# A change to a kernel

A Trainium2 kernel in raw Bass. Each change is traced through the code before it is run; then its result is given, and at the end why.

## The inputs

From the reference program:

~~~python
D_MODEL = 1024
BATCH = 1
SEQ = 512
DEPTH = 2
DEC_BATCH = 8
DEC_SEQ = 4
PAST_LEN = 256
PAGE_SIZE = 128
N_EVEN = (DEPTH + 1) // 2
N_ODD = DEPTH // 2
RET_HEADS = 4
RET_DK = 128
RET_DV = 128
RET_CHUNK = 128
RET_THETA = 10000.0
SG_GROUPS = 4
SG_CH = 128
SG_CHUNK = 128
RET_W = RET_HEADS * RET_DK
SG_W = SG_GROUPS * SG_CH
EVEN_IN = 4 * RET_W + 2 * SG_W
EVEN_OUT = RET_HEADS * RET_DV + SG_W
NSA_HEADS = 16
NSA_KV = 4
HEAD_DIM = D_MODEL // NSA_HEADS
NSA_REP = NSA_HEADS // NSA_KV
NSA_Q_W = NSA_HEADS * HEAD_DIM
NSA_KV_W = 6 * NSA_KV * HEAD_DIM
ODD_IN = NSA_Q_W + NSA_KV_W + 3 * NSA_HEADS
CMP_LEN = 32
CMP_STRIDE = 16
SEL_BLK = 64
SEL_TOPK = 16
SEL_QBLK = 64
WINDOW = 512
WIN_BLK = 128
ROPE_DIM = HEAD_DIM // 4
ROPE_THETA = 500000.0
ATTN_SCALE = HEAD_DIM ** -0.5
D_FF = ((8 * D_MODEL // 3 + 127) // 128) * 128
CONV_W = 3
EPS = 1e-6
NEG = -1e30
FORCE = 1e9
kernel_name = 'retnet_gmlp_nsa_convffn_hybrid_step'
~~~

The reference program's inputs, by name, type and shape:

~~~text
x_prompt: float32 [1, 512, 1024]
x_sample: float32 [8, 4, 1024]
state_ret: float32 [1, 8, 4, 128, 128]
cache_cmp: float32 [1, 20, 128, 2, 4, 64]
cache_sel: float32 [1, 20, 128, 2, 4, 64]
state_win: float32 [1, 8, 256, 2, 4, 64]
state_ffn: float32 [2, 8, 2, 5632]
page_table: int32 [8, 2]
norm_mix_pre: float32 [2, 1024]
norm_mix_post: float32 [2, 1024]
norm_ffn_pre: float32 [2, 1024]
norm_ffn_post: float32 [2, 1024]
e_w_in: float32 [1, 1024, 3072]
e_w_out: float32 [1, 1024, 1024]
e_sg_ln_g: float32 [1, 512]
e_sg_ln_b: float32 [1, 512]
e_sg_w: float32 [1, 4, 128, 128]
e_sg_b: float32 [1, 4, 128]
o_w_in: float32 [1, 1024, 2608]
o_w_out: float32 [1, 1024, 1024]
o_pe_k: float32 [1, 32, 64]
o_pe_v: float32 [1, 32, 64]
o_phi_k: float32 [1, 32, 64, 64]
o_phi_v: float32 [1, 32, 64, 64]
f_w_in: float32 [2, 1024, 5632]
f_conv_w: float32 [2, 3, 5632]
f_conv_b: float32 [2, 5632]
f_w_out: float32 [2, 2816, 1024]
~~~

## The kernel

This version passes the check below. Parts that the changes do not touch are left out, as marked.

~~~python
from contextlib import ExitStack
import numpy as np
import concourse.bass as bass
from concourse import mybir
F32 = mybir.dt.float32
F32R = mybir.dt.float32r
ALU = mybir.AluOpType
ACT = mybir.ActivationFunctionType
AX_X = mybir.AxisListType.X
P = 128
D = 1024
DC = D // P
SEQ, DB, DS = 512, 8, 4
NS = DB * DS
T = NS + SEQ
TH = T // 2
TQ = T // 4
NT = 1 + SEQ // P
RH, DK = 4, 128
FF = 2816
FH = FF // P // 2
G, R, HD = 4, 4, 64
# ... lines 23 to 28 stand in the diff
NBLK = (2 * DB + 1) * NCS
EPS = 1e-6
SCALE = HD ** -0.5
NEG = -1e30
BIG = 3e38
UNIT = 2048
THETA_E = 1.0 / (10000.0 ** np.linspace(0.0, 1.0, DK // 2))
THETA_O = 1.0 / (500000.0 ** (np.arange(0, 16, 2) / 16.0))
GAMMA = 1.0 - 2.0 ** (-5.0 - np.arange(RH))
def tile_start(t):
    return 0 if t == 0 else NS + P * (t - 1)
def shape_constants():
    pos = np.concatenate([np.tile(PAST + np.arange(DS), DB), np.arange(SEQ)]).astype(np.float64)
# ... lines 42 to 68 left out
    c["same_s"] = same.astype(np.float64)
    c["row_of_s"] = (np.arange(DS)[:, None] == (s % DS)[None, :]).astype(np.float64)
    c["batch_of"] = (s[:, None] // DS == np.arange(DB)[None, :]).astype(np.float64)
    c["ident"] = np.eye(P)
    sel = np.zeros((P, 4, P))
    for q in range(4):
        sel[32 * q, q] = 1
    c["spread"] = sel.reshape(P, -1)
    x = np.arange(SEQ)
    c["causal"] = np.where(x[None, :] - (SEQ - P) <= i[:, None], 0, NEG)
    cm, cv = np.zeros((P, 4, NCP)), np.zeros((P, 4, NCP))
    for t in range(4):
        ok = (np.arange(NCP) * 16 + 31)[None, :] <= (P * t + i)[:, None]
# ... lines 82 to 88 stand in the diff
    c["pair_of"] = pj.reshape(P, -1)
    return {k: np.ascontiguousarray(v, dtype=np.float32) for k, v in c.items()}
CONSTANTS = shape_constants()
# ... lines 92 to 97 left out
        for half in range(2):
# ... lines 99 to 114 left out
class Order:
    def __init__(self, eng, chain):
        self.eng, self.chain, self.count, self.last = eng, chain, {}, None
    def __call__(self, ins, sem=None):
        sem = self.chain if sem is None else sem
# ... lines 120 to 122 left out
    def wait(self):
        self.eng.wait_ge(*self.last)
def build_program(nc, a, o):
    with ExitStack() as ctx:
        sems = {}
        def sem(name):
            if name not in sems:
                sems[name] = ctx.enter_context(nc.semaphore(name))
            return sems[name]
        place = {"at": 16512}
        def sb(name, shape, dt=F32, at=None):
            size = int(np.prod(shape[1:])) * 4
            size = (size + 31) // 32 * 32
            off = place["at"] if at is None else at
            assert off + size <= nc.sbuf_usable_end, (name, off, size)
            t = nc.alloc_sbuf_tensor_at(name, shape, dt, offset=off)
            if at is None:
                place["at"] = off + size
            return t
        xT = sb("xT", [P, DC, T])
        hH, hL = sb("hH", [P, DC, T], F32R), sb("hL", [P, DC, T], F32R)
# ... lines 144 to 150 left out
        kcs = sb("kcs", [P, DB, 2, NCS])
        vcs = sb("vcs", [2 * NCS, DB, P])
        pe_bias = sb("pe_bias", [P, 2])
        rq, rr = sb("rq", [P, TQ]), sb("rr", [P, TQ])
        R0 = place["at"]
# ... lines 156 to 193 left out
        place["at"] = sin_at
        qds, inner_s = sb("qds", [P, RH, NS]), sb("inner_s", [NS, RH, NS])
        hsqs = [swp, cosE]
        place["at"] = R0
        xin = sb("xin", [P, NT, D])
        gin = sb("gin", [8, D])
        phiK, phiV = sb("phiK", [P, CL, P]), sb("phiV", [P, CL, P])
        cT = sb("cT", [P, 2, 2 * DB + 1, PAST])
        pages = sb("pages", [P, 4, 512])
        pe_in = sb("pe_in", [CL, 2, P])
        vct = sb("vct", [P, DB, 2, NCS], at=R0 + (DC + 2) * T * 4)
        place["at"] = R0
# ... lines 206 to 212 stand in the diff
        place["at"] = O1
        qTj, ksT, kwT = sb("qTj", [P, R, SEQ]), sb("ksT", [P, 2, SEQ]), sb("kwT", [P, 2, SEQ])
        sm, pr, pT = sb("sm", [P, 2, SEQ]), sb("pr", [P, 2, SEQ]), sb("pT", [P, 2, SEQ])
        causal = sb("causal_sb", [P, SEQ])
        cmask, cvalid = sb("cmask", [P, 4, NCP]), sb("cvalid", [P, 4, NCP])
# ... lines 218 to 236 stand in the diff
        b4, b5, b6, b7 = (misc[:, n, :] for n in range(4))
        scratch = nc.dram_tensor("gate_scratch", (NS, 16, 3), F32).ap()
        def halves(ap):
# ... lines 240 to 246 left out
        phase = sem("phase")
# ... lines 248 to 271 left out
        ret_ready, mixed, mix_ready = sem("ret_ready"), sem("mixed"), sem("mix_ready")
        rows_land, rows_turned, rows_ev = sem("rows_land"), sem("rows_turned"), sem("rows_ev")
        prev_set, tap0, conv_done, gelu_done = sem("prev_set"), sem("tap0"), sem("conv_done"), sem("gelu_done")
# ... lines 275 to 283 stand in the diff
        c_scored, c_sub, c_exped, c_ready, c_turned, c_ev = (sem("c_scored"), sem("c_sub"), sem("c_exped"), sem("c_ready"),
# ... lines 285 to 309 stand in the diff
        def unit_source(u):
            kind, layer, n, _ = UNITS[u]
            s = u % 2
# ... lines 313 to 341 left out
        def _(sp):
            for u in range(LAST_UNIT):
# ... lines 344 to 351 left out
                for dst, src in unit_source(u):
                    sp.dma_start(dst, src).then_inc(raw_ready[u % 2], 16)
        @block.tensor
        def _(pe):
            order = Order(pe, pe_c)
            def turn(out, in_, sem_=None, k=P, base=0):
                ins = pe.transpose(out, in_, ident[base:base + k, base:base + k])
                if sem_ is not None:
                    order(ins, sem_)
                return ins
# ... lines 362 to 364 left out
            def feature_chunk(u, j, nk, xh, xl, fill=None, ks=None):
# ... lines 366 to 368 left out
                for n_k, k in enumerate(ks or range(nk)):
                    if fill is not None:
                        pe.wait_ge(h_ready, DC * fill + n_k + 1)
                    at = k * width + (j * P if width == 256 else 0)
# ... lines 373 to 431 left out
            pe.wait_ge(page_ev, DB * NPG)
# ... lines 433 to 480 left out
            def sample_scores():
                pe.wait_ge(roped, 8)
                for h in range(RH):
                    turn(b6[0:NS, h * P:(h + 1) * P], kT[:, h, 0:NS], kns_turned if h == RH - 1 else None)
                for h in range(RH):
                    ins = pe.matmul(b7[0:NS, h * NS:(h + 1) * NS], kT[:, h, 0:NS], qT[:, h, 0:NS], start=True, stop=True)
                order(ins, ins_done)
# ... lines 488 to 527 left out
            for n in range(12):
# ... lines 529 to 533 left out
                else:
                    for j in range(2):
                        feature_chunk(u, j, DC, hH, hL)
                        if n >= 8 and j == 0:
                            if n == 8:
                                pe.wait_ge(mix_ready, NT)
# ... lines 540 to 551 left out
            for h in range(RH):
                pe.wait_ge(hsq, h + 1)
                for n in range(2):
                    ins = pe.matmul(gemm[last % 2][32 * h:32 * h + 32, n, 0:TH], mean_k[:, :], hsqs[h % 2][:, n * TH:(n + 1) * TH],
# ... lines 556 to 560 left out
            for h in range(RH):
                if h:
                    pe.wait_ge(ret_ready, h)
# ... lines 564 to 570 stand in the diff
                    for j in range(2):
                        feature_chunk(first + i, j, DC, hH, hL, fill if i == j == 0 else None, MIX_FIRST)
# ... lines 573 to 576 left out
            def rows_in_turned(layer):
                pe.wait_ge(rows_land, ROWS_LAND * (layer + 1))
                for i in range(FH):
# ... lines 580 to 582 left out
                    turn(b7[:, (i % 4) * P:(i % 4 + 1) * P], rows_in[:, i * P:(i + 1) * P],
# ... lines 584 to 630 left out
            for z in range(4):
                if z >= 2:
                    pe.wait_ge(cp_ev, z - 1)
# ... lines 634 to 637 left out
            pe.wait_ge(cp_ev, 4)
# ... lines 639 to 643 left out
            pe.wait_ge(cp_set, 2)
# ... lines 645 to 647 left out
            def scores(n):
                j, qt, g2, r, br = attention_unit(n)
# ... lines 650 to 675 left out
            def mix_values(n):
                j, qt, g2, r, br = attention_unit(n)
                g, grp = 2 * j + g2, n // 8
                pe.wait_ge(p_ev[n % 2], n // 2 + 1)
                if n % 8 == 0 and grp >= 2:
                    pe.wait_ge(o_lo, grp - 1)
# ... lines 682 to 690 left out
            for j in range(2):
                if j:
                    pe.wait_ge(c_ev, 8)
                for z in range(6):
                    n = 6 * j + z
                    if n >= 2:
                        pe.wait_ge(qk_ev, n - 1)
                    for t in range(4):
                        if z < R:
                            src = qN[:, t + 1, (j * R + z) * P:(j * R + z + 1) * P]
                        else:
                            src = kvN[:, t + 1, (2 * (z - 3)) * 256 + j * P:(2 * (z - 3)) * 256 + (j + 1) * P]
                        turn(misc[:, 2 + n % 2, t * P:(t + 1) * P], src, qk_turned if t == 3 else None)
                pe.wait_ge(qk_ev, 6 * (j + 1))
                for n in range(64 * j, 64 * j + 67):
                    if n < 64 * j + 64:
                        scores(n)
                    if 64 * j + 2 <= n < 64 * j + 66:
                        turn_probs(n - 2)
# ... lines 710 to 768 stand in the diff
            spread_rstd(6)
            ffn(1, 4, 7)
            finish_turn = range(DC)
            for m in finish_turn:
                pe.wait_ge(x_ready, DC * (FINAL_POST + 1))
                for half in range(2):
# ... lines 775 to 778 left out
                    for z, t in enumerate(tiles):
                        w = NS if t == 0 else P
                        turn(misc[0:w, n % 2, z * P:(z + 1) * P],
                             xT[:, m, tile_start(t):tile_start(t) + w], out_turned if z == len(tiles) - 1 else None)
        @block.scalar
        def _(act):
            order = Order(act, act_c)
            def activate(out, in_, func, sem_=None, **kw):
                order(act.activation(out, in_, func, **kw), sem_)
# ... lines 788 to 821 left out
            for n in range(DB * NPG):
                b, pg = n // NPG, n % NPG
# ... lines 824 to 830 left out
            def take_blocks(z):
# ... lines 832 to 834 left out
                activate((kcs, vct)[z][:, :, :, :].rearrange("p b j m -> p j b m"),
                         b7[:, 0:2 * DB * NCS].rearrange("p (j b m) -> p j b m", j=2, b=DB), ACT.Identity, cmp_ev,
                         bias=pe_bias[:, z:z + 1])
# ... lines 838 to 950 left out
            for n in range(11):
# ... lines 952 to 954 left out
                for t in range(NT):
                    c = FIRST_CHUNK[u] + t
                    ps = chunk_ready(c)[:, 0, :]
                    if what < 4:
                        activate(heads_of(t, what), ps[:, 0:256].rearrange("p (r d) -> p r d", r=R), ACT.Copy, evacuated[c % 2])
                    elif what < 10:
                        activate(kvN[:, t, (what - 4) * 256:(what - 3) * 256], ps[:, 0:256], ACT.Copy, evacuated[c % 2])
                    else:
                        activate(gN[:, t, :], ps[:, 0:48], ACT.Sigmoid, evacuated[c % 2])
            for z in range(4):
                act.wait_ge(cp_turned, z + 1)
                activate(cPT[:, z, :], misc[:, z % 2, :], ACT.Copy, cp_ev)
            act.wait_ge(cp_done, 2)
            for z in range(2):
# ... lines 969 to 975 stand in the diff
                keys = (qt + 1) * P
                act.wait_ge(masked, n + 1)
                if n >= 2:
                    act.wait_ge(p_turned, n - 1)
                activate(pr[:, n % 2, 0:keys], sm[:, n % 2, 0:keys], ACT.Exp, exped, bias=negmax[:, n % 2:n % 2 + 1], scale=-1.0,
                         accum_out=rsum[:, n % 2:n % 2 + 1])
                if n % 8 == 0:
                    act.wait_ge(c_sub, n // 8 + 1)
                    activate(cs[:, :, :], cs[:, :, :], ACT.Exp, c_exped, scale=SCALE)
# ... lines 985 to 998 left out
            def heads_hi(grp):
                j, qt, g2, _, _ = attention_unit(8 * grp)
                act.wait_ge(v_done, 8 * (grp + 1))
                c0 = 2 * (2 * j + g2)
                activate(hH[:, c0:c0 + 2, NS + qt * P:NS + (qt + 1) * P], misc[:, grp % 2, 0:2 * P].rearrange("p (c q) -> p c q", c=2), ACT.Copy, o_hi)
            for j in range(2):
                for z in range(6):
# ... lines 1006 to 1009 left out
                    activate(qTj[:, z, :] if z < R else (ksT, kwT)[z - R][:, j, :], misc[:, 2 + n % 2, :], ACT.Copy, qk_ev)
                for n in range(64 * j, 64 * j + 67):
# ... lines 1012 to 1015 left out
                    if n >= 64 * j + 3:
                        if (n - 3) % 8 == 1 and n - 3 > 64 * j + 8:
# ... lines 1018 to 1058 stand in the diff
            norm_fill(3, 4)
            ffn(1, 7)
            for n in range(2 * DC):
                m, half = n // 2, n % 2
                act.wait_ge(out_turned, n + 1)
                if half == 0:
                    activate(yout[0:NS, 0, m * P:(m + 1) * P], misc[0:NS, 0, 0:P], ACT.Copy)
                    activate(yout[:, 1, m * P:(m + 1) * P], misc[:, 0, P:2 * P], ACT.Copy, out_ev)
                else:
                    activate(yout[:, 2:5, m * P:(m + 1) * P], misc[:, 1, 0:3 * P].rearrange("p (t f) -> p t f", t=3), ACT.Copy, out_ev)
        @block.vector
        def _(dve):
# ... lines 1071 to 1093 left out
            def residual(n):
# ... lines 1095 to 1102 left out
                order.wait()
# ... lines 1104 to 1116 left out
            def layer_norm():
# ... lines 1118 to 1121 left out
                order.wait()
                order(dve.tensor_reduce(lns[:, 3, :], allx, AX_X, ALU.add))
                order.wait()
                order(dve.tensor_scalar(lns[:, 0, :], lns[:, 3, :], -1.0 / P, None, ALU.mult))
                order.wait()
                order(dve.tensor_tensor(allx, allx, per_group(0), ALU.add))
                for t in range(NT):
                    order.wait()
                    order(dve.tensor_tensor(lnt[:, :], svn[:, t, :], svn[:, t, :], ALU.mult))
                    order.wait()
                    order(dve.tensor_reduce(lns[:, 1, 4 * t:4 * t + 4], by4(lnt[:, :]), AX_X, ALU.add),
                          ln_var if t == NT - 1 else None)
            def layer_norm_scaled():
# ... lines 1135 to 1139 left out
                order.wait()
                order(dve.tensor_tensor(allx, allx, per_group(3), ALU.mult))
                for op, vec in ((ALU.mult, lng), (ALU.add, lnb)):
                    order.wait()
                    order(dve.tensor_tensor(svn[:, :, :], svn[:, :, :], vec[:, :].unsqueeze(1).to_broadcast([P, NT, 512]), op),
                          svn_ready if vec is lnb else None)
            def rope(c, what, j):
                rc = 2 * what + j
                dst, h = (qT, rc) if what < 2 else (kT, rc - 4)
                scale = 1.0 if what < 2 else DK ** -0.5
# ... lines 1150 to 1153 left out
                order.wait()
# ... lines 1155 to 1175 left out
            def sample_scores():
                dve.wait_ge(kns_turned, 1)
                order(dve.tensor_tensor(kNs[:, :, :], by4(b6[0:NS, :]), kdec[0:NS, 4:8].unsqueeze(2).to_broadcast([NS, 4, P]), ALU.mult), ks_ready)
                order(dve.tensor_tensor(qds[:, :, :], qT[:, :, 0:NS], qdecs[:, :, :], ALU.mult), qds_ready)
                dve.wait_ge(ins_done, 1)
                order(dve.tensor_tensor(inner_s[:, :, :], b7[0:NS, 0:4 * NS].rearrange("p (h i) -> p h i", h=4), decs[:, :, :], ALU.mult), ins_ready)
# ... lines 1182 to 1255 left out
            def ffn(layer):
                first = F0 if layer == 0 else F1
                for half in range(2):
                    for i in range(FH):
                        u, e = first + half * (FH + DC) + i, (2 * layer + half) * FH + i
                        U = up[e % 2]
                        for j in range(2):
# ... lines 1263 to 1265 left out
                            order.wait()
# ... lines 1267 to 1292 left out
            order.wait()
            meet(dve, order, 2)
            for n in range(11):
# ... lines 1296 to 1298 left out
                if what in (4, 6, 8, 0, 1, 2, 3):
# ... lines 1300 to 1302 left out
                    if what < 4:
                        x = qN[:, :, (what // 2) * 512:(what // 2) * 512 + 512].rearrange("p t (r g d) -> p t r g d", r=R, g=2)[:, :, :, what % 2, :]
                    else:
                        x = kvN[:, :, (what - 4) * 256:(what - 3) * 256].rearrange("p t (g d) -> p t g d", g=G)
                    x1, x2 = x[:, :, :, 0:8], x[:, :, :, 8:16]
                    ta, tb, tc, td = (rt[:, z, :].rearrange("p (t h d) -> p t h d", t=NT, h=4) for z in range(4))
                    cos = cosO[:, :, :].unsqueeze(2).to_broadcast([P, NT, 4, 8])
                    sin = sinO[:, :, :].unsqueeze(2).to_broadcast([P, NT, 4, 8])
                    for dst, p1, p2 in ((ta, x1, cos), (tb, x2, sin), (tc, x2, cos), (td, x1, sin)):
                        order(dve.tensor_tensor(dst, p1, p2, ALU.mult))
                    order.wait()
# ... lines 1314 to 1325 stand in the diff
                keys = (qt + 1) * P
                dve.wait_ge(s_done, n + 1)
                if n >= 2:
                    dve.wait_ge(exped, n - 1)
                order(dve.tensor_tensor_reduce(sm[:, n % 2, 0:keys], gemm[0][:, n % 2, 0:keys], causal[:, SEQ - keys:SEQ], -SCALE, BIG,
                                               ALU.add, ALU.min, negmax[:, n % 2:n % 2 + 1]), masked)
                if n % 8 == 0:
# ... lines 1333 to 1336 left out
                    order(dve.tensor_tensor(cs[:, :, :], b6[:, 0:R * NCP].rearrange("p (r m) -> p r m", r=R),
                                            cmask[:, qt, :].unsqueeze(1).to_broadcast([P, R, NCP]), ALU.add))
                    order.wait()
                    order(dve.tensor_reduce(cmx[:, :], cs[:, :, :], AX_X, ALU.max))
                    order.wait()
                    order(dve.tensor_tensor(cs[:, :, :], cs[:, :, :], cmx[:, :].unsqueeze(2).to_broadcast([P, R, NCP]), ALU.subtract), c_sub)
            def scale(n):
                j, qt, g2, r, br = attention_unit(n)
# ... lines 1345 to 1348 left out
                order.wait()
                gate = gN[:, qt + 1, (br + 1) * 16 + g * R + r:(br + 1) * 16 + g * R + r + 1]
                order(dve.tensor_scalar(pr[:, n % 2, 0:keys], pr[:, n % 2, 0:keys], rscale[:, n % 2:n % 2 + 1], gate, ALU.mult, ALU.mult), scaled)
                if n % 8 == 0:
                    dve.wait_ge(c_exped, n // 8 + 1)
                    order(dve.tensor_reduce(crs[:, 0, :], cs[:, :, :], AX_X, ALU.add))
                    order.wait()
                    order(dve.tensor_tensor(cs[:, :, :], cs[:, :, :], cvalid[:, qt, :].unsqueeze(1).to_broadcast([P, R, NCP]), ALU.mult))
                    order(dve.reciprocal(crs[:, 1, :], crs[:, 0, :]))
                    order.wait()
                    order(dve.tensor_tensor(crs[:, 0, :], crs[:, 1, :], gN[:, qt + 1, g * R:(g + 1) * R], ALU.mult))
                    order.wait()
# ... lines 1361 to 1369 left out
            def heads_lo(grp):
                j, qt, g2, _, _ = attention_unit(8 * grp)
                dve.wait_ge(o_hi, grp + 1)
                c0 = 2 * (2 * j + g2)
                cols = slice(NS + qt * P, NS + (qt + 1) * P)
                order(dve.tensor_tensor(hL[:, c0:c0 + 2, cols], misc[:, grp % 2, 0:2 * P].rearrange("p (c q) -> p c q", c=2),
                                        hH[:, c0:c0 + 2, cols].bitcast(F32), ALU.subtract), o_lo)
            dve.wait_ge(b_in, BIN_LOADS)
            for j in range(2):
                for n in range(64 * j, 64 * j + 67):
                    if n >= 64 * j + 3:
                        take_probs(n - 3)
                    if 64 * j + 1 <= n < 64 * j + 65:
                        scale(n - 1)
                    if n < 64 * j + 64:
                        mask(n)
                    if n >= 64 * j + 3:
                        if (n - 3) % 8 == 1 and n - 3 > 64 * j + 8:
                            heads_lo((n - 3) // 8 - 1)
# ... lines 1389 to 1395 stand in the diff
            dve.wait_ge(z_exped, 1)
            order(dve.tensor_reduce(rss[:, :, 2], css[:, :, :], AX_X, ALU.add))
            order.wait()
            order(dve.reciprocal(rsc[:, :, 2], rss[:, :, 2]))
            order.wait()
            dve.wait_ge(gs_in, GS_LOADS)
            order(dve.tensor_tensor(rsc[:, :, 2], rsc[:, :, 2], gS[:, :, 0], ALU.mult))
            order.wait()
            order(dve.tensor_tensor(css[:, :, :], css[:, :, :], rsc[:, :, 2].unsqueeze(2).to_broadcast([P, DB, NCS]), ALU.mult))
            order.wait()
            for j in range(2):
                order(dve.tensor_tensor(cpb[:, :, j, :], css[:, :, :], pair_of[:, j, :].unsqueeze(1).to_broadcast([P, DB, NCS]), ALU.mult),
                      z_ready if j else None)
            for b in range(DB):
# ... lines 1410 to 1427 stand in the diff
            norm_fill(6, 4)
            ffn(1)
            residual(7)
        @block.gpsimd
        def _(pool):
            order = Order(pool, pool_c)
            for dst, src in ((ident[:, :], a["ident"]), (spread[:, :, :], a["spread"].rearrange("p (q m) -> p q m", q=4)),
                             (xin[0:NS, 0, :], a["x_sample"].rearrange("b s d -> (b s) d")),
                             (xin[:, 1:NT, :], a["x_prompt"][0].rearrange("(t p) d -> p t d", p=P)),
                             (gin[0:2, :], a["norm_mix_pre"]), (gin[2:4, :], a["norm_mix_post"]),
                             (gin[4:6, :], a["norm_ffn_pre"]), (gin[6:8, :], a["norm_ffn_post"])):
                pool.dma_start(dst, src).then_inc(loads, 16)
            order(pool.memset(mean_d[:, :], 1.0 / D), consts)
# ... lines 1441 to 1446 left out
            def load_page(n):
                if n >= 4:
                    pool.wait_ge(page_turned, n - 3)
                page = pool.value_load(a["page_table"][n // NPG:n // NPG + 1, n % NPG:n % NPG + 1], min_val=0, max_val=N_POOL - 1)
                pool.dma_start(pages[:, n % 4, :], a["cache_cmp"][0, page].rearrange("t z g d -> t (z g d)")).then_inc(page_in[n % 4], 16)
# ... lines 1452 to 1458 left out
            for dst, src in ((decay[:, :, :], by4(a["decay"])), (decs[:, :, :], by4(a["decay_s"])),
# ... lines 1460 to 1465 left out
                pool.dma_start(dst, src).then_inc(e_in, 16)
# ... lines 1467 to 1483 left out
            def ffn(layer):
# ... lines 1485 to 1489 left out
                order.wait()
# ... lines 1491 to 1523 left out
            for dst, src in ((cosO[:, :, :], a["cos_odd"].rearrange("p (t d) -> p t d", t=NT)),
                             (sinO[:, :, :], a["sin_odd"].rearrange("p (t d) -> p t d", t=NT))):
                pool.dma_start(dst, src).then_inc(o_in, 16)
            for phi in (phiK2, phiV2):
                order(pool.memset(phi[:, :, :], 0.0))
            order.wait()
# ... lines 1530 to 1533 left out
            pool.dma_start(win_out[:, 0:PAST, :], a["state_win"][0].rearrange("b s z g d -> b s (z g d)")).then_inc(rows_out_done, 16)
            pool.wait_ge(o_ropes, 7)
            for br, name in enumerate(("cmp_rows", "sel_rows", "win")):
                dst = o[f"{name}_prompt"][0, 0].rearrange("(t p) z g d -> p t (z g d)", p=P)
                pool.dma_start(dst, kvN[:, 1:NT, 512 * br:512 * br + 512]).then_inc(rows_out_done, 16)
                if br < 2:
                    dst = o[f"{name}_sample"][0].rearrange("b s z g d -> (b s) (z g d)")
                    pool.dma_start(dst, kvN[0:NS, 0, 512 * br:512 * br + 512]).then_inc(rows_out_done, 16)
                else:
                    for b in range(DB):
                        pool.dma_start(win_out[b, PAST:KS, :], kvN[DS * b:DS * (b + 1), 0, 512 * br:512 * br + 512]).then_inc(rows_out_done, 16)
# ... lines 1545 to 1549 left out
                pool.dma_start(scratch[:, :, e], gN[0:NS, 0, 16 * e:16 * e + 16], allow_slow_non_contiguous=True).then_inc(gates_out, 16)
            meet(pool, order, 3)
# ... lines 1552 to 1576 stand in the diff
            pool.dma_start(o["y_sample"].rearrange("b s d -> (b s) d"), yout[0:NS, 0, :]).then_inc(out_stored, 16)
            pool.dma_start(o["y_prompt"][0].rearrange("(t p) d -> p t d", p=P), yout[:, 1:NT, :]).then_inc(out_stored, 16)
# ... lines 1579 to 1584 left out
N_POOL = (DB * NPG * 5 + 3) // 4
ODD_LOADS = 16 * 6
BIN_LOADS = 16 * 3
ROWS_OUT = 16 * (1 + 3 + 2 + DB)
GS_LOADS = 16 * (G * R + 2)
# ... lines 1590 to 1615 left out
~~~

## The check

Each version is built for the chip and then run in the instruction-level simulator with its race detector on. The run must end, and the outputs must be finite and agree with the reference within bounds. A version can fail by a data race, a semaphore race, a deadlock, NaN or inf, wrong values, a read of memory that it has not written, or a refusal by the build. The simulator fills memory that was never written with NaN and refuses most reads of bytes that still belong to an earlier tile.

## Change 1, to the kernel above

~~~diff
--- before.py
+++ after.py
@@ -23,6 +23,7 @@
 PAST, PAGE = 256, 128
 NPG = PAST // PAGE
 KS = PAST + DS
+KW = PAST + NS
 NCP = (SEQ - 32) // 16 + 1
 NCS = (PAST + DS - 32) // 16 + 1
 CL = 32
@@ -82,7 +83,10 @@
         cm[:, t], cv[:, t] = np.where(ok, 0, NEG), ok
     c["cmp_mask"], c["cmp_valid"] = cm.reshape(P, -1), cv.reshape(P, -1)
     n = i % 4
-    c["mask_s"] = np.concatenate([np.zeros((P, PAST)), np.where(np.arange(DS)[None, :] <= n[:, None], 0, NEG)], 1)
+    new = np.full((P, DB, DB, DS), NEG)
+    for b in range(DB):
+        new[:, b, b, :] = np.where(np.arange(DS)[None, :] <= n[:, None], 0, NEG)
+    c["mask_new"] = new.reshape(P, -1)
     pj = np.zeros((P, 2, NCS))
     for j in range(2):
         pj[:, j] = ((i // 64) == j)[:, None]
@@ -206,7 +210,6 @@
         qN, kvN, gN = sb("qN", [P, NT, D]), sb("kvN", [P, NT, 3 * 512]), sb("gN", [P, NT, 48])
         cosO, sinO, rt = sb("cosO", [P, NT, 8]), sb("sinO", [P, NT, 8]), sb("rt", [P, 4, NT * 32])
         kcP, vcP, vcPt = sb("kcP", [P, 2, NCP]), sb("vcP", [NCP, 2, P]), sb("vcPt", [P, 2, NCP])
-        qS = sb("qS", [P, DB, 2, 32])
         O1 = place["at"]
         phiK2, phiV2 = sb("phiK2", [P, CL, P]), sb("phiV2", [P, CL, P])
         cPT = sb("cPT", [P, 4, SEQ])
@@ -218,19 +221,18 @@
         cs, cmx, cpT = sb("cs", [P, R, NCP]), sb("cmx", [P, R]), sb("cpT", [NCP, R, P])
         negmax, rsum, rscale = sb("negmax", [P, 2]), sb("rsum", [P, 2]), sb("rscale", [P, 2])
         crs = sb("crs", [P, 2, R])
+        qS = sb("qS", [P, DB, 2, 2, 32])
+        gS, mask_new, pair_of = sb("gS", [P, DB, 3]), sb("mask_new_sb", [P, DB, NS]), sb("pair_of_sb", [P, 2, NCS])
+        mask_s = sb("mask_s", [P, 2, KW])
+        rows0 = sb("rows0", [P, 2, 2, NPG, 512], at=R0)
+        rows1 = sb("rows1", [P, 2, 2, NPG, 512], at=R0 + (NT * D + 1536) * 4)
+        row_slot = [rows0[:, 0], rows0[:, 1], rows1[:, 0], rows1[:, 1]]
         place["at"] = O1
-        rowsb = sb("rowsb", [P, 2, 2, NPG, 512], at=R0)
-        newb = sb("newb", [DS, 2, 2, 512])
-        kTs = sb("kTs", [P, 2, 2, KS])
-        mask_s, pair_of = sb("mask_s_sb", [P, KS]), sb("pair_of_sb", [P, 2, NCS])
-        sms, prs, pTs = sb("sms", [P, 2, KS]), sb("prs", [P, 2, KS]), sb("pTs", [P, 2, 3, P])
+        kTs = sb("kTs", [P, 2, 2, 2, KW])
+        sms, prs, pTs = sb("sms", [P, 2, 2, KW]), sb("prs", [P, 2, 2, KW]), sb("pTs", [P, 2, 3, P])
         css, csm, cpb = sb("css", [P, DB, NCS]), sb("csm", [P, DB]), sb("cpb", [P, DB, 2, NCS])
         cpTs = sb("cpTs", [2 * NCS, DB, P])
-        oc = sb("oc", [P, DB, HD])
-        gS = sb("gS", [P, DB, 3])
         nms, rss, rsc = sb("nms", [P, DB, 2]), sb("rss", [P, DB, 3]), sb("rsc", [P, DB, 3])
-        oacc = sb("oacc", [P, 2, HD])
-        oSt = sb("oSt", [P, DC, NS])
         yout = sb("yout", [P, NT, D], at=R0 + DC * T * 4 + 64)
         gemm = [ctx.enter_context(nc.psum_tensor(f"gemm{n}", [P, 2, 512], F32)) for n in range(2)]
         misc = ctx.enter_context(nc.psum_tensor("misc", [P, 4, 512], F32))
@@ -275,9 +277,9 @@
         gated_ready, act_hi, act_ready = sem("gated_ready"), sem("act_hi"), sem("act_ready")
         tail_set, tail_turned, tail_ev, rows_stored = sem("tail_set"), sem("tail_turned"), sem("tail_ev"), sem("rows_stored")
         o_in, o_ropes = sem("o_in"), sem("o_ropes")
-        cp_turned, cp_ev, cp_done, cp_set, vp_turned, vp_ev = (sem("cp_turned"), sem("cp_ev"), sem("cp_done"), sem("cp_set"),
-                                                               sem("vp_turned"), sem("vp_ev"))
-        qs_turned, qs_zero, qs_ev = sem("qs_turned"), sem("qs_zero"), sem("qs_ev")
+        cp_turned, cp_ev, cp_done, cp_set, vp_turned = (sem("cp_turned"), sem("cp_ev"), sem("cp_done"), sem("cp_set"),
+                                                               sem("vp_turned"))
+        qs_turned = sem("qs_turned")
         qk_turned, qk_ev = sem("qk_turned"), sem("qk_ev")
         s_done, masked, exped, scaled, p_turned = sem("s_done"), sem("masked"), sem("exped"), sem("scaled"), sem("p_turned")
         p_ev, v_done = [sem("p_ev0"), sem("p_ev1")], sem("v_done")
@@ -285,25 +287,33 @@
                                                              sem("c_turned"), sem("c_ev"))
         o_hi, o_lo = sem("o_hi"), sem("o_lo")
         rows_out_done, gates_out, gs_in, b_in = sem("rows_out_done"), sem("gates_out"), sem("gs_in"), sem("b_in")
-        row_in = [sem("row_in0"), sem("row_in1")]
+        row_in = [sem(f"row_in{n}") for n in range(4)]
         z_scored, z_sub, z_exped, z_ready, z_turned, z_ev = (sem("z_scored"), sem("z_sub"), sem("z_exped"), sem("z_ready"),
                                                              sem("z_turned"), sem("z_ev"))
         ks_turned, ks_ev, ss_done, s_masked, s_exped, s_scaled = (sem("ks_turned"), sem("ks_ev"), sem("ss_done"), sem("s_masked"),
                                                                   sem("s_exped"), sem("s_scaled"))
-        ps_turned, ps_ev, os_done, os_ev, ot_turned, ot_ev = (sem("ps_turned"), sem("ps_ev"), sem("os_done"), sem("os_ev"),
-                                                              sem("ot_turned"), sem("ot_ev"))
+        ps_turned, ps_ev, os_done, m_set, kn_turned, kn_ev = (sem("ps_turned"), sem("ps_ev"), sem("os_done"), sem("m_set"),
+                                                              sem("kn_turned"), sem("kn_ev"))
         out_turned, out_ev, out_stored = sem("out_turned"), sem("out_ev"), sem("out_stored")
         RS = misc[:, 1:3, 0:TH]
         N_BAR = 4
         MIX_FIRST = (4, 5, 6, 7, 0, 1, 2, 3)
         block = ctx.enter_context(nc.Block())
-        def meet(eng, order, n):
+        def meet(eng, order, n, wait=True):
             order(eng.drain(), phase)
-            eng.wait_ge(phase, N_BAR * (n + 1))
+            if wait:
+                eng.wait_ge(phase, N_BAR * (n + 1))
         FILL_AFTER = [0, E_OUT, F0, O_IN, F1]
         NORM_GAIN = [0, 2, 4, 6, 1, 3, 5, 7]
         def heads_of(t, g):
             return qN[:, t, (g // 2) * 512:(g // 2) * 512 + 512].rearrange("p (r g d) -> p r g d", r=R, g=2)[:, :, g % 2, :]
+        def sample_heads(z):
+            j, g2, r2 = z // 4, (z // 2) % 2, z % 2
+            c0 = 2 * (2 * j + g2)
+            src = gemm[1][64 * g2:64 * g2 + 64, :, :].rearrange("p a (b j g r n) -> p (a b) j g r n", b=4, j=2, g=2, n=DS)
+            def dst(h):
+                return h[64 * r2:64 * r2 + 64, c0:c0 + 2, 0:NS].rearrange("p c (b n) -> p c b n", b=DB)
+            return dst, src[:, :, j, g2, r2:r2 + 3:2, :].rearrange("p b c n -> p c b n")
         def attention_unit(n):
             grp, w = n // 8, n % 8
             return grp // 8, (grp % 8) // 2, grp % 2, w // 2, w % 2
@@ -564,7 +574,7 @@
                 for n in range(2):
                     ins = pe.matmul(misc[:, 2 + n, 0:TH], spread[:, h, :], kT[:, 1, n * TH:(n + 1) * TH], start=True, stop=True)
                 order(ins, hspread)
-            meet(pe, order, 1)
+            meet(pe, order, 1, wait=False)
             def project_out(first, fill, n):
                 for i in range(4):
                     unit(first + i)
@@ -710,59 +720,72 @@
                     if n >= 64 * j + 3:
                         mix_values(n - 3)
             meet(pe, order, 4)
+            def rows_turn(b):
+                pe.wait_ge(row_in[b % 4], 48 * (b // 4 + 1))
+                for br in range(2):
+                    n = 2 * b + br
+                    if b:
+                        pe.wait_ge(ks_ev, n - 1)
+                    for j in range(2):
+                        for pg in range(NPG):
+                            ins = turn(misc[:, br, (2 * j + pg) * P:(2 * j + pg + 1) * P], row_slot[b % 4][:, br, pg, j * P:(j + 1) * P])
+                    order(ins, ks_turned)
+            def sample_scores(b):
+                for br in range(2):
+                    n = 2 * b + br
+                    pe.wait_ge(ks_ev, n + 1)
+                    if b:
+                        pe.wait_ge(s_masked, n - 1)
+                    for j in range(2):
+                        ins = pe.matmul(gemm[0][64 * j:64 * j + 64, br, 0:KW], qS[:, b, j, :, :],
+                                        kTs[:, b % 2, br, j, :], start=True, stop=True)
+                    order(ins, ss_done)
+            for z in range(4):
+                turn(misc[:, 2, z * NS:(z + 1) * NS], kvN[0:NS, 0, (2 * (z // 2) + 2) * 256 + (z % 2) * P:(2 * (z // 2) + 2) * 256 + (z % 2 + 1) * P],
+                     kn_turned if z == 3 else None, k=NS)
             for b in range(DB):
-                for g in range(G):
-                    ins = pe.matmul(gemm[1][32 * g:32 * g + 32, 0, b * NCS:(b + 1) * NCS], qS[64 * (g % 2):64 * (g % 2) + 64, b, g // 2, :],
-                                    kcs[64 * (g % 2):64 * (g % 2) + 64, b, g // 2, :], start=True, stop=True)
+                for j in range(2):
+                    ins = pe.matmul(gemm[0][64 * j:64 * j + 64, 0, b * NCS:(b + 1) * NCS], qS[:, b, j, :, :], kcs[:, b, j, :], start=True, stop=True)
             order(ins, z_scored)
+            rows_turn(0)
+            pe.wait_ge(kn_ev, 2)
+            pe.wait_ge(z_sub, 1)
+            sample_scores(0)
             pe.wait_ge(z_ready, 1)
             for b in range(DB):
                 turn(gemm[1][0:2 * NCS, b // 4, (b % 4) * P:(b % 4 + 1) * P], cpb[:, b, :, :].rearrange("p j m -> p (j m)"),
                      z_turned if b == DB - 1 else None)
-            pe.wait_ge(z_ev, 1)
             for b in range(DB):
-                pe.wait_ge(row_in[b % 2], 64 * (b // 2 + 1))
-                for br in range(2):
-                    n = 2 * b + br
-                    if n:
-                        pe.wait_ge(ks_ev, n)
-                    for j in range(2):
-                        for pg in range(NPG):
-                            turn(misc[:, j, pg * P:(pg + 1) * P], rowsb[:, b % 2, br, pg, j * P:(j + 1) * P])
-                        turn(misc[:, j, PAST:KS], newb[0:DS, b % 2, br, j * P:(j + 1) * P], ks_turned if j else None, k=DS)
-                    pe.wait_ge(ks_ev, n + 1)
-                    if n >= 2:
-                        pe.wait_ge(s_masked, n - 1)
-                    for g in range(G):
-                        half = slice(64 * (g % 2), 64 * (g % 2) + 64)
-                        ins = pe.matmul(gemm[0][32 * g:32 * g + 32, br, 0:KS], qS[half, b, g // 2, :], kTs[half, br, g // 2, :], start=True, stop=True)
-                    order(ins, ss_done)
+                if b + 1 < DB:
+                    rows_turn(b + 1)
                 for br in range(2):
                     n = 2 * b + br
                     pe.wait_ge(s_scaled, n + 1)
-                    if n >= 2:
-                        pe.wait_ge(ps_ev, 2 * (n - 1))
+                    if b:
+                        pe.wait_ge(ps_ev, 2 * b)
                     for kt in range(3):
-                        w = P if kt < 2 else DS
-                        turn(misc[0:w, 2 + br, kt * P:(kt + 1) * P], prs[:, br, kt * P:kt * P + w], ps_turned if kt == 2 else None)
-                pe.wait_ge(ps_ev, 4 * (b + 1))
-                if b:
-                    pe.wait_ge(os_ev, b)
-                for g in range(G):
-                    out = gemm[1][32 * g:32 * g + 32, 0, 0:HD]
+                        w = P if kt < 2 else NS
+                        turn(misc[0:w, 2 + br, kt * P:(kt + 1) * P], prs[:, b % 2, br, kt * P:kt * P + w], ps_turned if kt == 2 else None)
+                if b + 1 < DB:
+                    sample_scores(b + 1)
+                if b == 0:
+                    pe.wait_ge(z_ev, 1)
+                pe.wait_ge(ps_ev, 2 * (b + 1))
+                for j in range(2):
+                    at = (b % 4) * P + 64 * j
+                    out = gemm[1][:, b // 4, at:at + 64]
                     for br in range(2):
                         for kt in range(3):
-                            k = P if kt < 2 else DS
-                            v = (rowsb[:, b % 2, br, kt, :] if kt < 2 else newb[0:DS, b % 2, br, :])[:, 256 + g * HD:256 + (g + 1) * HD]
-                            pe.matmul(out, pTs[0:k, br, kt, 32 * g:32 * g + 32], v, start=(br == 0 and kt == 0), stop=False)
-                    ins = pe.matmul(out, cpTs[:, b, 32 * g:32 * g + 32], vcs[:, b, (g % 2) * HD:(g % 2 + 1) * HD], start=False, stop=True)
+                            k = P if kt < 2 else NS
+                            if kt < 2:
+                                v = row_slot[b % 4][:, br, kt, 256 + j * P:256 + (j + 1) * P]
+                            else:
+                                v = kvN[0:NS, 0, (2 * br + 3) * 256 + j * P:(2 * br + 3) * 256 + (j + 1) * P]
+                            pe.matmul(out, v, pTs[0:k, br, kt, 64 * j:64 * j + 64], start=(br == 0 and kt == 0), stop=False)
+                    ins = pe.matmul(out, vcs[:, b, :], cpTs[:, b, 64 * j:64 * j + 64], start=False, stop=True)
                 order(ins, os_done)
-                pe.wait_ge(os_ev, b + 1)
-                if b:
-                    pe.wait_ge(ot_ev, 2 * b)
-                turn(gemm[1][0:HD, 1, 0:P], oacc[:, b % 2, :], ot_turned)
-            meet(pe, order, 5)
-            pe.wait_ge(o_lo, 17)
+            meet(pe, order, 5, wait=False)
+            pe.wait_ge(o_lo, 16 + 8)
             project_out(O_OUT, None, 5)
             for m in range(DC):
                 square_sum(6, m, sqm)
@@ -969,7 +992,7 @@
                 activate((kcP, vcPt)[z][:, :, :], b7[:, z * 2 * NCP:(z + 1) * 2 * NCP].rearrange("p (j m) -> p j m", j=2),
                          ACT.Identity, cp_set, bias=pe_bias[:, z:z + 1])
             act.wait_ge(vp_turned, 1)
-            activate(vcP[:, :, :], b4[0:NCP, 0:2 * P].rearrange("p (j e) -> p j e", j=2), ACT.Copy, vp_ev)
+            activate(vcP[:, :, :], b4[0:NCP, 0:2 * P].rearrange("p (j e) -> p j e", j=2), ACT.Copy)
             meet(act, order, 3)
             def exps(n):
                 _, qt, _, _, _ = attention_unit(n)
@@ -1018,41 +1041,43 @@
                             heads_hi((n - 3) // 8 - 1)
                 heads_hi(8 * j + 7)
             meet(act, order, 4)
+            def take_keys(b):
+                for br in range(2):
+                    n = 2 * b + br
+                    act.wait_ge(ks_turned, n + 1)
+                    if b >= 2:
+                        act.wait_ge(ss_done, n - 3)
+                    activate(kTs[:, b % 2, br, :, 0:PAST], misc[:, br, :].rearrange("p (j t) -> p j t", j=2), ACT.Copy, ks_ev)
+            def sample_exps(b):
+                for br in range(2):
+                    n = 2 * b + br
+                    act.wait_ge(s_masked, n + 1)
+                    if b >= 2:
+                        act.wait_ge(ps_turned, n - 3)
+                    activate(prs[:, b % 2, br, :], sms[:, b % 2, br, :], ACT.Exp, s_exped, bias=nms[:, b, br:br + 1], scale=-1.0, accum_out=rss[:, b, br:br + 1])
+            act.wait_ge(kn_turned, 1)
+            for slot in range(2):
+                activate(kTs[:, slot, :, :, PAST:KW], misc[:, 2, 0:4 * NS].rearrange("p (e j t) -> p e j t", e=2, j=2), ACT.Copy, kn_ev)
+            take_keys(0)
             act.wait_ge(z_sub, 1)
             activate(css[:, :, :], css[:, :, :], ACT.Exp, z_exped, scale=SCALE)
+            sample_exps(0)
             act.wait_ge(z_turned, 1)
             activate(cpTs[:, :, :], gemm[1][0:2 * NCS, :, :].rearrange("p a (b e) -> p (a b) e", b=4), ACT.Copy, z_ev)
             for b in range(DB):
-                for br in range(2):
-                    n = 2 * b + br
-                    act.wait_ge(ks_turned, n + 1)
-                    if n >= 2:
-                        act.wait_ge(ss_done, n - 1)
-                    activate(kTs[:, br, :, :], misc[:, 0:2, 0:KS], ACT.Copy, ks_ev)
-                for br in range(2):
-                    n = 2 * b + br
-                    act.wait_ge(s_masked, n + 1)
-                    if n >= 2:
-                        act.wait_ge(ps_turned, n - 1)
-                    activate(prs[:, br, :], sms[:, br, :], ACT.Exp, s_exped, bias=nms[:, b, br:br + 1], scale=-1.0, accum_out=rss[:, b, br:br + 1])
-                for br in range(2):
-                    n = 2 * b + br
-                    act.wait_ge(ps_turned, n + 1)
-                    if b:
-                        act.wait_ge(os_done, b)
-                    activate(pTs[:, br, 0:2, :], misc[:, 2 + br, 0:2 * P].rearrange("p (k q) -> p k q", k=2), ACT.Copy, ps_ev)
-                    activate(pTs[0:DS, br, 2, :], misc[0:DS, 2 + br, 2 * P:3 * P], ACT.Copy, ps_ev)
-                act.wait_ge(os_done, b + 1)
-                if b >= 2:
-                    act.wait_ge(ot_turned, b - 1)
-                activate(oacc[:, b % 2, :], gemm[1][:, 0, 0:HD], ACT.Copy, os_ev)
-                act.wait_ge(ot_turned, b + 1)
-                for half in range(2):
-                    src = gemm[1][0:HD, 1, 0:P].rearrange("p (g r n) -> p g r n", g=G, n=DS)
-                    activate(oSt[64 * half:64 * half + 64, :, DS * b:DS * (b + 1)].rearrange("p (g r) n -> p g r n", g=G),
-                             src[:, :, half:half + 3:2, :], ACT.Copy, ot_ev)
-            order.wait()
-            activate(hH[:, :, 0:NS], oSt[:, :, :], ACT.Copy, o_hi)
+                if b + 1 < DB:
+                    take_keys(b + 1)
+                act.wait_ge(ps_turned, 2 * (b + 1))
+                if b:
+                    act.wait_ge(os_done, b)
+                activate(pTs[:, :, 0:2, :], misc[:, 2:4, 0:2 * P].rearrange("p e (k q) -> p e k q", k=2), ACT.Copy, ps_ev)
+                activate(pTs[0:NS, :, 2, :], misc[0:NS, 2:4, 2 * P:3 * P], ACT.Copy, ps_ev)
+                if b + 1 < DB:
+                    sample_exps(b + 1)
+            act.wait_ge(os_done, DB)
+            for z in range(8):
+                dst, src = sample_heads(z)
+                activate(dst(hH), src, ACT.Copy, o_hi)
             meet(act, order, 5)
             project_out(O_OUT, 5)
             next_squares(6, 2, sqm)
@@ -1314,12 +1339,15 @@
                     order(dve.tensor_tensor(x1, ta, tb, ALU.subtract))
                     order(dve.tensor_tensor(x2, tc, td, ALU.add), o_ropes)
                     order.wait()
-            order(dve.memset(qS[:, :, :, :], 0.0))
+            dve.wait_ge(cp_done, 2)
+            order(dve.memset(qS[:, :, :, :, :], 0.0))
             dve.wait_ge(qs_turned, 1)
             order.wait()
             for j in range(2):
-                order(dve.tensor_copy(qS[:, :, j, 0:16].rearrange("p b (r n) -> p r b n", r=R),
-                                      b6[:, j * P:(j + 1) * P].rearrange("p (r b n) -> p r b n", r=R, b=DB)), qs_ev)
+                for g2 in range(2):
+                    half = slice(64 * g2, 64 * g2 + 64)
+                    order(dve.tensor_copy(qS[half, :, j, g2, 0:16].rearrange("p b (r n) -> p r b n", r=R),
+                                          b6[half, j * P:(j + 1) * P].rearrange("p (r b n) -> p r b n", r=R, b=DB)))
             meet(dve, order, 3)
             def mask(n):
                 _, qt, _, _, _ = attention_unit(n)
@@ -1389,7 +1417,7 @@
                 heads_lo(8 * j + 7)
             meet(dve, order, 4)
             dve.wait_ge(z_scored, 1)
-            cpsum = gemm[1][:, 0, 0:DB * NCS].rearrange("p (b m) -> p b m", b=DB)
+            cpsum = gemm[0][:, 0, 0:DB * NCS].rearrange("p (b m) -> p b m", b=DB)
             order(dve.tensor_reduce(csm[:, :], cpsum, AX_X, ALU.max))
             order.wait()
             order(dve.tensor_tensor(css[:, :, :], cpsum, csm[:, :].unsqueeze(2).to_broadcast([P, DB, NCS]), ALU.subtract), z_sub)
@@ -1410,18 +1438,21 @@
                 for br in range(2):
                     n = 2 * b + br
                     dve.wait_ge(ss_done, n + 1)
-                    if n >= 2:
-                        dve.wait_ge(s_exped, n - 1)
-                    order(dve.tensor_tensor_reduce(sms[:, br, :], gemm[0][:, br, 0:KS], mask_s[:, :], -SCALE, BIG, ALU.add, ALU.min,
+                    dve.wait_ge(m_set, b + 1)
+                    if b >= 2:
+                        dve.wait_ge(s_exped, n - 3)
+                    order(dve.tensor_tensor_reduce(sms[:, b % 2, br, :], gemm[0][:, br, 0:KW], mask_s[:, b % 2, :], -SCALE, BIG, ALU.add, ALU.min,
                                                    nms[:, b, br:br + 1]), s_masked)
                 for br in range(2):
                     n = 2 * b + br
                     dve.wait_ge(s_exped, n + 1)
                     order(dve.reciprocal(rsc[:, b, br:br + 1], rss[:, b, br:br + 1]))
                     order.wait()
-                    order(dve.tensor_scalar(prs[:, br, :], prs[:, br, :], rsc[:, b, br:br + 1], gS[:, b, br + 1:br + 2], ALU.mult, ALU.mult), s_scaled)
-            dve.wait_ge(o_hi, 17)
-            order(dve.tensor_tensor(hL[:, :, 0:NS], oSt[:, :, :], hH[:, :, 0:NS].bitcast(F32), ALU.subtract), o_lo)
+                    order(dve.tensor_scalar(prs[:, b % 2, br, :], prs[:, b % 2, br, :], rsc[:, b, br:br + 1], gS[:, b, br + 1:br + 2], ALU.mult, ALU.mult), s_scaled)
+            for z in range(8):
+                dve.wait_ge(o_hi, 16 + 8)
+                dst, src = sample_heads(z)
+                order(dve.tensor_tensor(dst(hL), src, dst(hH).bitcast(F32), ALU.subtract), o_lo)
             meet(dve, order, 5)
             project_out(O_OUT)
             residual(5)
@@ -1552,25 +1583,36 @@
             for dst, src in ((causal[:, :], a["causal"]), (cmask[:, :, :], by4(a["cmp_mask"])), (cvalid[:, :, :], by4(a["cmp_valid"]))):
                 pool.dma_start(dst, src).then_inc(b_in, 16)
             pool.wait_ge(gates_out, 48)
-            pool.wait_ge(rows_out_done, ROWS_OUT)
-            pool.wait_ge(b_in, BIN_LOADS)
-            meet(pool, order, 4)
             order(pool.memset(gS[:, :, :], 0.0))
+            order(pool.memset(mask_s[:, :, :], 0.0))
             order.wait()
             for g in range(G):
                 for r in range(R):
                     at = 32 * g + DS * r
                     pool.dma_start(gS[at:at + DS, :, :], scratch.rearrange("(b n) h e -> n h b e", b=DB)[:, g * R + r, :, :]).then_inc(gs_in, 16)
-            for dst, src in ((mask_s[:, :], a["mask_s"]), (pair_of[:, :, :], a["pair_of"].rearrange("p (j m) -> p j m", j=2))):
+            for dst, src in ((mask_new[:, :, :], a["mask_new"].rearrange("p (b m) -> p b m", b=DB)),
+                             (pair_of[:, :, :], a["pair_of"].rearrange("p (j m) -> p j m", j=2))):
                 pool.dma_start(dst, src).then_inc(gs_in, 16)
+            pool.wait_ge(gs_in, GS_LOADS)
+            def load_rows(b):
+                for pg in range(NPG):
+                    page = pool.value_load(a["page_table"][b:b + 1, pg:pg + 1], min_val=0, max_val=N_POOL - 1)
+                    pool.dma_start(row_slot[b % 4][:, 0, pg, :], a["cache_sel"][0, page].rearrange("t z g d -> t (z g d)")).then_inc(row_in[b % 4], 16)
+                pool.dma_start(row_slot[b % 4][:, 1, :, :], a["state_win"][0, b].rearrange("(q t) z g d -> t q (z g d)", q=NPG)).then_inc(row_in[b % 4], 16)
+            pool.wait_ge(qk_ev, 12)
+            for b in range(2):
+                load_rows(b)
+            pool.wait_ge(rows_out_done, ROWS_OUT)
+            pool.wait_ge(b_in, BIN_LOADS)
+            meet(pool, order, 4)
             for b in range(DB):
                 if b >= 2:
-                    pool.wait_ge(os_done, b - 1)
-                for pg in range(NPG):
-                    page = pool.value_load(a["page_table"][b:b + 1, pg:pg + 1], min_val=0, max_val=N_POOL - 1)
-                    pool.dma_start(rowsb[:, b % 2, 0, pg, :], a["cache_sel"][0, page].rearrange("t z g d -> t (z g d)")).then_inc(row_in[b % 2], 16)
-                pool.dma_start(rowsb[:, b % 2, 1, :, :], a["state_win"][0, b].rearrange("(q t) z g d -> t q (z g d)", q=NPG)).then_inc(row_in[b % 2], 16)
-                pool.dma_start(newb[:, b % 2, :, :], kvN[DS * b:DS * (b + 1), 0, 512:1536].rearrange("s (e w) -> s e w", e=2)).then_inc(row_in[b % 2], 16)
+                    pool.wait_ge(s_masked, 2 * (b - 1))
+                order(pool.tensor_copy(mask_s[:, b % 2, PAST:KW], mask_new[:, b, :]), m_set)
+                if b + 2 < DB:
+                    if b >= 2:
+                        pool.wait_ge(os_done, b - 1)
+                    load_rows(b + 2)
             meet(pool, order, 5)
             ffn(1)
             pool.wait_ge(out_ev, 2 * DC)
~~~

### Trace

1. Hunks in order.
- `KW = PAST + NS` = 288; constant `mask_s` becomes `mask_new` [128, 8·32].
- `qS` moves behind `crs` and gains a g2 axis. `gS`, `mask_new`, `pair_of`, `mask_s` follow it; `rows0`/`rows1` give four row slots; `kTs`, `sms`, `prs` are doubled; `newb`, `oacc`, `oSt` go.
- `vp_ev`, `qs_zero`, `qs_ev`, `os_ev`, `ot_*` go; `m_set`, `kn_*` and four `row_in` come. `meet` may skip its wait. `sample_heads` is new.
- PE: meets 1 and 5 do not wait; the sample attention is pipelined, with K=128 scores in `gemm[0]` and transposed outputs in `gemm[1]`.
- ACT, DVE and Pool follow; Pool loads rows 0 and 1 before meet 4.

2. Space. Bytes from R0: qN 20480, kvN 30720, gN 960, cos/sin 320, rt 2560, kcP 256, vcP 1024, vcPt 256, so O1 = 56576, 2048 lower than before. From O1: qTj to pT 28672, causal 2048, masks 1024, cs 512, cmx 32, cpT 2048, three small 96, crs 32: 34464. Then qS 4096 (to 38560), gS 96, mask_new 1024, pair_of 128, mask_s 2304: 42112. The end is R0+98688; the old end was 58624+40960 = 99584. Nothing grows.

3. Does the moved `qS` hit live data? phiK2, phiV2 and cPT fill O1..O1+40960, and qS at 34464..38560 lies inside cPT. DVE now has `dve.wait_ge(cp_done, 2)` ahead of the memset. ACT uses the same count as the end of the compression products, and PE passes `pe.wait_ge(cp_ev, 4)` first, so cPT's writers and readers are both behind it. DVE holds nothing at that point that the compression needs, since the ropes come earlier, so no cycle.

4. `gS`, `mask_new` and `pair_of` also lie in cPT's bytes. Pool writes them after `meet(pool, order, 3)`, which PE reaches after the compression. The sample group at O1 adds up to 9216+4608+4608+3072+480+32+960+4096+64+96+96 = 27328, below 34464, so it leaves qS and the masks alone. It overlays attention buffers, but every engine waits at meet 4 before using it.

5. Early row loads. rows0 covers R0..16384, inside qN (to 20480). Pool waits `qk_ev` 12, so all twelve groups of turns from qN have been evacuated; sample rows of qN were turned before meet 3. rows1 starts at (5120+1536)·4 = 26624, exactly where kvN's t=0 row ends (20480+6144), and covers prompt rows that `mix_values` reads. Slots 2 and 3 are first loaded after meet 4 and after `rows_out_done`. kvN t=0, which the new products still read, survives.

6. Row slot counts. Three DMAs give 48; PE waits `48 * (b // 4 + 1)`. For b=4, Pool at trip 2 waits `os_done` 1, so batch 0's products have finished with slot 0. At trip 5 batch 7 waits `os_done` 4: batch 3 is done. Increments for a slot's second load thus follow the first wait.

7. Layout. qS column is 32·g2+4·r+n, with the other 64 partitions zero, so a K=128 product gives the right head at row 64j+32g2+4r+n = 32g+4r+n, the same row that the gS DMA uses. The transposed product puts (g2,d) on partitions and 64j+32g2+4r+n in columns; `sample_heads` takes partitions 64·g2 and column group g2. 512 = 4·2·2·8·4, so its r axis has 8, of which r2 and r2+2 are taken. The target is chunk 2g + r//2, half r%2. That is head g·4+r.

8. Is the mask right? New columns hold all 32 sample rows; `new[:, b, b, :]` opens only batch b's four, causal by i%4. The past is zeroed by Pool's memset of `mask_s`, then `order.wait()`. `mask_new` is landed at `gs_in` GS_LOADS = 18 DMAs: 16 gates plus 2. The copy at b=2 waits `s_masked` 2, which is batch 0's two reads. DVE waits `m_set` b+1.

9. Start-up of the loop. PE: kn turns into misc 2, z scores in `gemm[0]` bank 0, rows_turn(0) into misc 0 and 1, then `kn_ev` 2 and `z_sub` 1, so DVE is done with bank 0 before scores(0). ACT: kn copies, take_keys(0), css exp, sample_exps(0), z_turned. DVE: z_sub, z_exped, z_ready, then mask(0). ACT waits s_masked, which needs ss_done, which PE gives before waiting z_ready. No cycle.

10. Middle trip b=3. rows_turn(4) waits `ks_ev` 7 and 8, given by take_keys(3). take_keys(4) waits `ss_done` 5 and 6: scores 4 and 5, batch 2, which held slot 0. scores(4) waits `s_masked` 7, 8: batch 3's reads of the same banks. The prob turns wait `ps_ev` 6, ACT's last read of misc 2 and 3. pTs is rewritten after `os_done` 3. sample_exps(4) waits `ps_turned` 5, 6: batch 2. DVE's sms write for batch 4 waits `s_exped` 5, 6. Last trip b=7 skips the prefetches and all counts still exist.

11. `gemm[1]`: cpb turns fill it, ACT copies under `z_ev`, and PE waits that before its first product. Each (b, j) group opens with `start=True`, which the Trainium skill's PSUM page says clears bits over the bank, not data; groups run one after another, so finished columns stay. All K tiles start at row 0.

12. Final heads. ACT reads `gemm[1]` after `os_done` 8; DVE waits `o_hi` 24 = 16+8, so the two never read its banks together. DVE takes one PSUM input and one SBUF input, so the page's limit of one PSUM tensor and the vector page's quadrant rule for two SBUF inputs both hold. Free dims are c, b, n: three.

13. Meet 5 without a wait: could PE overwrite `gemm[1]`? `pe.wait_ge(o_lo, 16 + 8)` follows DVE's last read, itself behind ACT's. It also covers hH and hL. Later products stop at evacuations that ACT makes after its own meet.

14. Meet 1 without a wait: PE's later phase increment needs ACT and DVE past meet 1, so it cannot stand in for a missing one. The first project_out chunk waits `h_ready` per k; which gemm bank was last read, and by whom, is in left-out lines. The hspread readers of misc 2 and 3 lie before DVE's and ACT's meets, and square sums come after evacuations.

15. Removed semaphores: `vp_ev` and `qs_ev` were raised on data used after meet 3, where all four engines wait. No printed line still names one; left-out lines cannot be checked.

16. Weighing: no fault was found. The riskiest new access is the row load into qN before meet 4, closed by `pool.wait_ge(qk_ev, 12)`; next is qS over cPT, closed by `dve.wait_ge(cp_done, 2)`. What remains is the unwaited meet 1 with its hidden bank use and the 3-D stationary operand `qS[:, b, j, :, :]`. The forecast is a pass.

Verdict before the run: it passes the check (chance of passing: 82 in 100).

### Result

The version passed the check.

## Why change 1 passed

A near version failed with a data race:

~~~text
PsumBankConflict: PSUM bank conflict (core 0): DVE READ(gemm1) and the earlier Activation READ(gemm1) both use PSUM bank 2, partitions 0-31, and nothing orders them: the earlier instruction is Activation instruction #842 and engine DVE is only synchronized with Activation instructions through #837.
Prior Instruction I-15713 : ACT Activation out=[dt.float32r@hH_50_set+280704:[[4352, 64], [544, 2], [1, 32]]] in=[dt.float32@gemm1_set+68:[[1024, 64], [8, 2], [128, 8], [1, 4]], 0, 1, 0] func=ActivationFunctionType.Copy  update:S[o_hi]++1
[cut]
~~~

From that version to this one:

~~~diff
--- before.py
+++ after.py
@@ -1451,5 +1451,5 @@
                     order(dve.tensor_scalar(prs[:, b % 2, br, :], prs[:, b % 2, br, :], rsc[:, b, br:br + 1], gS[:, b, br + 1:br + 2], ALU.mult, ALU.mult), s_scaled)
             for z in range(8):
-                dve.wait_ge(o_hi, 16 + z + 1)
+                dve.wait_ge(o_hi, 16 + 8)
                 dst, src = sample_heads(z)
                 order(dve.tensor_tensor(dst(hL), src, dst(hH).bitcast(F32), ALU.subtract), o_lo)
~~~

The version holds where ACT and DVE both read `gemm[1]` for the sample heads. Eight ACT copies write `dst(hH)`, and eight DVE subtractions read the same PSUM columns. Each instruction covers 64 partitions and both halves of `gemm[1]`, so every pair with equal g2 shares a bank and quadrant.

`dve.wait_ge(o_hi, 16 + 8)` keeps them apart: 16 increments come from `heads_hi` and 8 from the `sample_heads` copies, so ACT's last copy is complete before DVE's first read.

The near version had `16 + z + 1`. At z=0 it waited for 17, the first copy only. The printed ACT instruction starts at `gemm1_set+68`; 68 = 64·1 + 32·0 + 4·1 gives j=1, g2=0, r2=1, so z=5. The gap 842 − 837 = 5 makes #837 the z=0 copy, so the racing DVE read is the z=0 subtraction. Data order was right there; the shared bank was not.

The deciding rule is in the message and in the Trainium skill's PSUM page: two engines may not access one bank and quadrant at once, reads against reads included.

The trace in hindsight. No step's conclusion proved false. One detail of step 5 is wrong: of the twelve groups that `qk_ev` counts, eight turn from `qN` and four from `kvN`, so the wait still covers every turn from `qN`. Step 12 decided the case: it read `o_hi` 24 as 16+8 and concluded that the two engines never read those banks together, exactly what the near version lacked. Step 16 ranked the row load into `qN` and `qS` over `cPT` as the riskiest accesses instead, though step 12 had closed the bank sharing.

Recounted: O1 56576, end 98688, the sample group 27328, `rows1` at 26624, 18 gate and mask loads, and the counts for b=3 in step 10.

Step 3 rests partly on the left-out increment of `cp_done`; steps 13, 14 and 15 also lean on left-out lines. The pass settles, for the simulator, the unwaited meet 1 and the stationary operand `qS[:, b, j, :, :]`; neither was run on a chip.

To carry over. When two engines read the same PSUM result in a row of slices, check that the second engine's wait covers all of the first engine's reads in that bank and quadrant. A wait that follows slice by slice orders the data but not the bank.
